# A change to a kernel

A Trainium2 kernel in Tile. Each change is traced through the code before it is run; then its result is given, and at the end why.

## The inputs

From the reference program:

~~~python
D_MODEL = 1024
BATCH = 1
SEQ = 1024
DEPTH = 2
N_HEADS = 8
N_KV_HEADS = 2
HEAD_DIM = 64
ATTN_WIDTH = N_HEADS * HEAD_DIM
KV_WIDTH = N_KV_HEADS * HEAD_DIM
WINDOW = 128
ROT_DIM = HEAD_DIM // 4
ROPE_THETA = 500000.0
HGRN_HEADS = 4
HGRN_HEAD_DIM = 128
HGRN_WIDTH = HGRN_HEADS * HGRN_HEAD_DIM
CHUNK = 64
NORM_EPS = 1e-6
MASK_VALUE = -1e30
SPLITS = (ATTN_WIDTH, KV_WIDTH, KV_WIDTH, ATTN_WIDTH,
          HGRN_WIDTH, HGRN_WIDTH, HGRN_WIDTH, HGRN_WIDTH,
          D_MODEL, D_MODEL)
IN_WIDTH = 2 * ATTN_WIDTH + 2 * KV_WIDTH + 4 * HGRN_WIDTH + 2 * D_MODEL
kernel_name = 'hybrid_swa_sink_hgrn2_gated_merge'
_drawn_inputs = setup_inputs
def setup_inputs(seed: int = 0) -> dict:
    key = jax.random.key(seed)
    ks = jax.random.split(key, 12)
    f32 = jnp.float32
    x = jax.random.normal(ks[0], (BATCH, SEQ, D_MODEL), f32)
    offsets = jax.random.randint(ks[1], (BATCH, 1), 0, 1024, dtype=jnp.int32)
    positions = (jnp.arange(SEQ, dtype=jnp.int32)[None, :] + offsets).astype(jnp.int32)
    norm_w = 1.0 + 0.02 * jax.random.normal(ks[2], (DEPTH, D_MODEL), f32)
    w_in = jax.random.normal(ks[3], (DEPTH, D_MODEL, IN_WIDTH), f32) * D_MODEL ** -0.5
    attn_sinks = 0.5 * jax.random.normal(ks[4], (DEPTH, N_HEADS), f32)
    hgrn_norm_w = 1.0 + 0.02 * jax.random.normal(ks[5], (DEPTH, HGRN_HEAD_DIM), f32)
    w_up_attn = jax.random.normal(ks[6], (DEPTH, ATTN_WIDTH, D_MODEL), f32) * ATTN_WIDTH ** -0.5
    w_up_hgrn = jax.random.normal(ks[7], (DEPTH, HGRN_WIDTH, D_MODEL), f32) * HGRN_WIDTH ** -0.5
    w_out = jax.random.normal(ks[8], (DEPTH, D_MODEL, D_MODEL), f32) * D_MODEL ** -0.5
    lb_logits = 0.1 * jax.random.normal(ks[9], (DEPTH, HGRN_WIDTH), f32)
    final_norm_w = 1.0 + 0.02 * jax.random.normal(ks[10], (D_MODEL,), f32)
    return {'x': x, 'positions': positions, 'norm_w': norm_w, 'w_in': w_in,
            'attn_sinks': attn_sinks, 'hgrn_norm_w': hgrn_norm_w, 'w_up_attn': w_up_attn,
            'w_up_hgrn': w_up_hgrn, 'w_out': w_out, 'lb_logits': lb_logits,
            'final_norm_w': final_norm_w}
def setup_inputs(seed=0):
    import zlib
    import numpy as np
    out = dict(_drawn_inputs(seed))
    spreads = {}
    factors = {'norm_w': 4.126,
     'attn_sinks': 27.08,
     'hgrn_norm_w': 6.191,
     'lb_logits': 8.0,
     'final_norm_w': 8.545}
    for name, (base, spread) in spreads.items():
        noise = np.random.default_rng([zlib.crc32(name.encode()), seed]).standard_normal(out[name].shape)
        drawn = base * np.exp(spread * noise) if base else spread * noise
        out[name] = __import__('jax').numpy.asarray(drawn.astype(out[name].dtype))
    for name, factor in factors.items():
        out[name] = (out[name] * factor).astype(out[name].dtype)
    return out
~~~

## The kernel

This version passes the check below. Parts that the changes do not touch are left out, as marked.

~~~python
import math
from contextlib import ExitStack
import numpy as np
import concourse.bass as bass
import concourse.tile as tile
from concourse import mybir
from concourse._compat import with_exitstack
F32 = mybir.dt.float32
F32R = mybir.dt.float32r
I32 = mybir.dt.int32
AF = mybir.ActivationFunctionType
ALU = mybir.AluOpType
AX = mybir.AxisListType
P = 128
T = 1024
D = 1024
DEPTH = 2
NB = T // P
KT = D // P
NH = 8
HD = 64
NHG = 4
EPS = 1e-6
THETA = 500000.0
HALF = 8
IN_W = 5376
OQ, OKV, OZ, OQH, OF, OI, OG, OGA, OGH = 0, 512, 768, 1280, 1792, 2304, 2816, 3328, 4352
NLEV = 7
NSLOT = 39
NPAIR = 15
AHEAD = (12, 11)
TURN = 9
GATE = (7, 8, 9, 10)
FILL = {14: 0, 15: 2, 16: 2, 19: 0, 21: 2, 24: 0}
@with_exitstack
def trunk_kernel(ctx, tc, x, positions, norm_w, w_in, attn_sinks, hgrn_norm_w, w_up_attn,
# ... lines 37 to 39 left out
    V, S, G, PE = nc.vector, nc.scalar, nc.gpsimd, nc.tensor
    cp = ctx.enter_context(tc.tile_pool(name="cp", bufs=1))
    wp = ctx.enter_context(tc.tile_pool(name="wp", bufs=2))
    sp = ctx.enter_context(tc.tile_pool(name="sp", bufs=NSLOT))
    ap_ = ctx.enter_context(tc.tile_pool(name="ap", bufs=2))
    st = ctx.enter_context(tc.tile_pool(name="st", bufs=3))
    hp = ctx.enter_context(tc.tile_pool(name="hp", bufs=4))
    dp = ctx.enter_context(tc.tile_pool(name="dp", bufs=1, space=bass.MemoryType.DRAM))
    pj = ctx.enter_context(tc.tile_pool(name="pj", bufs=3, space=bass.MemoryType.PSUM))
    ps = ctx.enter_context(tc.tile_pool(name="ps", bufs=5, space=bass.MemoryType.PSUM))
    def slot(shape, name, dt=F32):
        return sp.tile(shape, dt, tag="slot", name=name)
    def bank(shape, name):
        return ps.tile(shape, F32, tag="bank", name=name)
    def wait_too(ins, other):
        tc.add_manual_dep(ins.ins, other.ins.name,
                          mybir.DependencyInfo(mybir.DependencyClass.Sync, mybir.DependencyReason.DATA),
                          reason="together")
    def bcast_row(row, nm):
        t = slot([P, D], nm)
        nc.sync.dma_start(t, row.rearrange("(o d) -> o d", o=1).broadcast_to([P, D]))
        return t
# ... lines 62 to 66 left out
    junk = cp.tile([P, D], F32, name="junk")
    V.memset(junk[:, 0:1], 1.0)
    S.activation(junk[:, 0:1], junk[:, 0:1], AF.Sqrt)
    def load_x(b, L):
        xn = slot([P, D], f"x_{L}_{b}")
        nc.sync.dma_start(xn, (x[0] if L == 0 else xd)[b * P:(b + 1) * P])
        return xn
    def load_chunk(w, c0, nm, k=KT, wide=False):
        raw = slot([P, k, P], f"wr_{nm}") if wide else wp.tile([P, k, P], F32, tag="wraw", name=f"wr_{nm}", bufs=3)
        nc.sync.dma_start(raw, w[:, c0:c0 + P].rearrange("(k p) c -> p k c", p=P))
        return raw
    xns = [load_x(0, 0)]
    wt = cp.tile([P, KT], F32, name="wt")
    nc.sync.dma_start(wt, norm_w[0].rearrange("(k p) -> p k", p=P))
    xns.append(load_x(1, 0))
    ident = cp.tile([P, P], F32, name="ident")
# ... lines 83 to 86 left out
    wb = bcast_row(norm_w[0], "nw_0")
    raws += [load_chunk(w_in[0], (qkv[0][0], qkv[3][0], qkv[4][0], OGA)[j], f"p0_{j}", wide=j > 1) for j in range(2, 4)]
    xns += [load_x(b, 0) for b in range(2, NB)]
    xd = dp.tile([T, D], F32, name="xd")
    def rsqrt(ssum, n, scale, nm, root=False):
        ms = st.tile([P, NB], F32, tag="ms", name=f"ms_{nm}")[:, :n]
        V.tensor_scalar(out=ms, in0=ssum, scalar1=scale, scalar2=EPS, op0=ALU.mult, op1=ALU.add)
        y = st.tile([P, NB], F32, tag="y", name=f"y_{nm}")[:, :n]
        t = st.tile([P, NB], F32, tag="yt", name=f"yt_{nm}")[:, :n]
        if root:
            S.activation(t, ms, AF.Sqrt)
            V.reciprocal(y, t)
        else:
            yi = st.tile([P, NB], I32, tag="yi", name=f"yi_{nm}")[:, :n]
            V.tensor_scalar(out=yi, in0=ms.bitcast(I32), scalar1=1, scalar2=None, op0=ALU.logical_shift_right)
            V.tensor_scalar(out=y.bitcast(I32), in0=yi, scalar1=-1.0, scalar2=float(0x5F3759DF),
                            op0=ALU.mult, op1=ALU.add)
        for _ in range(1 if root else 3):
            V.tensor_tensor(out=t, in0=y, in1=y, op=ALU.mult)
            V.scalar_tensor_tensor(out=t, in0=t, scalar=-0.5, in1=ms, op0=ALU.mult, op1=ALU.mult)
            V.scalar_tensor_tensor(out=y, in0=t, scalar=1.5, in1=y, op0=ALU.add, op1=ALU.mult)
        return y
    def split_w(raw, nm, shape, eng=V):
        hi = wp.tile(shape, F32R, tag="whi", name=f"whi_{nm}")
        lo = wp.tile(shape, F32R, tag="wlo", name=f"wlo_{nm}")
        S.copy(hi, raw)
        eng.tensor_tensor(out=lo, in0=raw, in1=hi.bitcast(F32), op=ALU.subtract)
        return hi, lo
    def chunk(w, c0, nm, k=KT):
        return split_w(load_chunk(w, c0, nm, k), nm, [P, k, P])
    def proj3(acc, terms):
        n = len(terms)
        for i, (lh, ll, rh, rl) in enumerate(terms):
            PE.matmul(acc, lhsT=ll, rhs=rh, start=i == 0, stop=False)
            PE.matmul(acc, lhsT=lh, rhs=rl, start=False, stop=False)
            PE.matmul(acc, lhsT=lh, rhs=rh, start=False, stop=i == n - 1)
    class HT:
        def __init__(self, nm):
            self.hi = [[slot([P, 2, 512], f"hh_{nm}_{a}_{j}", F32R) for j in range(KT // 2)] for a in range(2)]
            self.lo = [[slot([P, 2, 512], f"hl_{nm}_{a}_{j}", F32R) for j in range(KT // 2)] for a in range(2)]
        def half(self, a, k):
            return self.hi[a][k // 2][:, k % 2], self.lo[a][k // 2][:, k % 2]
        def block(self, b, k):
            a, o = b // 4, (b % 4) * P
            h, l = self.half(a, k)
            return h[:, o:o + P], l[:, o:o + P]
    def norm_scale(xs, wb, nm):
        n = len(xs)
        ss = st.tile([P, NB], F32, tag="ss", name=f"ss_{nm}")[:, :n]
        for j in range(n):
            S.activation(junk, xs[j], AF.Square, accum_out=ss[:, j:j + 1])
        r = rsqrt(ss, n, 1.0 / D, nm)
        for j in range(n):
            V.scalar_tensor_tensor(out=xs[j], in0=xs[j], scalar=r[:, j:j + 1], in1=wb, op0=ALU.mult, op1=ALU.mult)
            yield xs[j]
    class Turned:
        def __init__(self, nm):
            self.t = [[slot([P, 2, 512], f"h32_{nm}_{a}_{j}") for j in range(KT // 2)] for a in range(2)]
    def norm_turn(ys, hT, hF, b0, nm):
        n = 0
        for b, y in enumerate(ys, b0):
            a, o = b // 4, (b % 4) * P
            n += 1
            for g in range(2):
                tp = bank([P, 4, P], f"tp_{nm}_{b}_{g}")
                for j in range(4):
                    k = 4 * g + j
                    PE.transpose(tp[:, j], y[:, k * P:(k + 1) * P], ident)
                for j in range(2):
                    S.copy(hF.t[a][2 * g + j][:, :, o:o + P], tp[:, 2 * j:2 * j + 2])
        a, o = b0 // 4, (b0 % 4) * P
        t = slice(o, o + n * P)
        for kp in range(KT // 2):
            S.copy(hT.hi[a][kp][:, :, t], hF.t[a][kp][:, :, t])
            V.tensor_tensor(out=hT.lo[a][kp][:, :, t], in0=hF.t[a][kp][:, :, t],
                            in1=hT.hi[a][kp][:, :, t].bitcast(F32), op=ALU.subtract)
    def combine(hF, parts, nm):
        for kp in range(2):
# ... lines 165 to 178 left out
    KS, TURNS = ((0, 1, 2, 3), (4, 5, 6, 7)), ((0, 2, 1, 3), (4, 6, 5, 7))
    def pair_first(wh, wl, hT, nm, groups, p1, res, ks=KS):
        for o, n in groups:
            acc = pj.tile([P, n], F32, tag="pj", name=f"pg_{nm}_{o}")
# ... lines 183 to 193 left out
    ORDERED = {V.engine, S.engine, PE.engine}
    def first_tokens(hT, hF, gate_half, first_chunk):
        for b in range(2):
            ss = st.tile([P, NB], F32, tag="ss", name=f"ss_n0_{b}")[:, :1]
# ... lines 198 to 201 left out
        whs = [wp.tile(shape, F32R, tag="whi", name=f"whi_p0_{j}") if j < 2 else
               slot(shape, f"wh_p0_{j}", F32R) for j in range(4)]
        wls = [wp.tile(shape, F32R, tag="wlo", name=f"wlo_p0_{j}") if j < 2 else
               slot(shape, f"wl_p0_{j}", F32R) for j in range(4)]
        def lower(j, eng):
            return eng.tensor_tensor(out=wls[j], in0=raws[j], in1=whs[j].bitcast(F32), op=ALU.subtract)
# ... lines 208 to 220 left out
        def start(j):
            its.append(gate_half(j, aw[j], [(0, 2 * P)], late, KS if j else TURNS))
        def store():
            late.pop(0)()
# ... lines 225 to 235 left out
        def turned(eng, *ks):
            for k in ks:
                dst, src, w = (hF.t[0][k // 2][:, k % 2, t], tps[k // 2][:, k % 2].rearrange("p b q -> p (b q)"),
                               wt[:, k:k + 1])
                if eng is S:
                    S.activation(dst, src, AF.Copy, scale=w)
                else:
                    V.tensor_scalar(out=dst, in0=src, scalar1=w, scalar2=None, op0=ALU.mult)
        sums = {b: st.tile([P, NB], F32, tag="ss", name=f"ss_n0_{b}")[:, :2] for b in (2, 4, 6)}
        def square(b):
            S.activation(junk, xns[b], AF.Square, accum_out=sums[b // 2 * 2][:, b % 2:b % 2 + 1])
        def weigh(b, r):
            for j in range(2):
                V.scalar_tensor_tensor(out=xns[b + j], in0=xns[b + j], scalar=r[:, j:j + 1], in1=wb, op0=ALU.mult,
                                       op1=ALU.mult)
# ... lines 251 to 274 left out
        for kp, src in enumerate(srcs):
# ... lines 276 to 278 left out
        def again(j):
            return gate_half(j, aw[j], [(2 * P, 2 * P)])
        def split_next(j):
            aw.append(first_chunk(0, j, True))
# ... lines 283 to 290 left out
        for kp, src in enumerate(srcs):
# ... lines 292 to 300 left out
    def pair(w, cols, parts, hT, nm, p1, use):
# ... lines 302 to 305 left out
        with ExitStack() as order:
# ... lines 307 to 316 left out
            h2 = wp.tile([P, 4, P], F32R, tag="whalf", name=f"wh_{nm}", bufs=1)
            l2 = wp.tile([P, 4, P], F32R, tag="wlalf", name=f"wl_{nm}", bufs=1)
            split = [S.copy(h2, a22).ins]
            split.append(V.tensor_tensor(out=l2, in0=a22, in1=h2.bitcast(F32), op=ALU.subtract).ins)
        prepared[:] = split
        def times(acc, wh, wl, rhs, start):
            for k in range(4):
                h, l = rhs(k)
                PE.matmul(acc, lhsT=wl[:, k], rhs=h, start=start and k == 0, stop=False, skip_group_check=not start)
                PE.matmul(acc, lhsT=wh[:, k], rhs=l, start=False, stop=False, skip_group_check=not start)
                PE.matmul(acc, lhsT=wh[:, k], rhs=h, start=False, stop=k == 3, skip_group_check=not start)
        def part(i):
            return lambda k: (parts[i][k // 2][0][:, k % 2], parts[i][k // 2][1][:, k % 2])
        def out(c):
            return hp.tile([P, 512], F32, tag="po", name=f"pq_{nm}_{c}")
        def add(out, in0, in1):
            V.tensor_tensor(out=out, in0=in0, in1=in1, op=ALU.add)
        def first(o, acc):
            if p1 is None:
                S.copy(o, acc)
            else:
                add(o, acc, p1)
        B = pj.tile([P, 512], F32, tag="pj", name=f"pb_{nm}")
        C = pj.tile([P, 512], F32, tag="pj", name=f"pc_{nm}")
        if p1 is None:
# ... lines 342 to 344 left out
            A = bank([P, 512], f"pa_{nm}")
# ... lines 346 to 372 left out
    def colsA(wh, wl, hT, nm, use, groups):
        for a, o, n in groups:
            acc = pj.tile([P, n], F32, tag="pj", name=f"pj_{nm}_{a}_{o}")
            terms = []
            for k in range(KT):
                h, l = hT.half(a, k)
                terms.append((wh[:, k], wl[:, k], h[:, o:o + n], l[:, o:o + n]))
            proj3(acc, terms)
            use(a, slice(o, o + n), slice(a * 512 + o, a * 512 + o + n), acc)
    H0, H1 = (0, 0, 512), (1, 0, 512)
    def projA(w, c0, hT, nm, use):
        wh, wl = chunk(w, c0, nm)
        colsA(wh, wl, hT, nm, use, [H0, H1])
    def split_slot(raw, nm, shape):
        hi = slot(shape, f"wh_{nm}", F32R)
        lo = slot(shape, f"wl_{nm}", F32R)
        S.copy(hi, raw)
        V.tensor_tensor(out=lo, in0=raw, in1=hi.bitcast(F32), op=ALU.subtract)
        return hi, lo
    def split_rows(w, c0, n, nm, first=0):
        g = 1024 // n
        res = {}
        for k in range(0, KT, g):
            raw = wp.tile([P, g, n], F32, tag="wraw", name=f"wr_{nm}_{k}", bufs=3)
            nc.sync.dma_start(raw, w[k * P:(k + g) * P, c0:c0 + n].rearrange("(k p) c -> p k c", p=P))
            hi, lo = (split_w if k < first else split_slot)(raw, f"{nm}_{k}", [P, g, n])
            for j in range(g):
                res[k + j] = (hi[:, j], lo[:, j])
        return res
    tabs = [dp.tile([P, T], F32, name=f"tabs_{i}") for i in range(2)]
    made = {}
    def constants():
        ones = cp.tile([P, 32], F32, name="ones")
        G.memset(ones, 1.0)
        side = cp.tile([P, P], F32, name="side")
        nc.sync.dma_start(side, c_side)
        upper = cp.tile([P, P], I32, name="upper")
        nc.sync.dma_start(upper, c_upper)
        never = cp.tile([P, 1], F32, name="never")
        G.memset(never, -1e30)
        mdiag = cp.tile([P, 32], F32, name="mdiag")
        nc.sync.dma_start(mdiag, c_diag)
        mlev = cp.tile([P, NLEV, 32], I32, name="mlev")
        nc.sync.dma_start(mlev, c_lev)
        freq = cp.tile([P, 1], F32, name="freq")
        nc.sync.dma_start(freq, c_freq)
        rows = P // HALF
        posi = cp.tile([P, T // rows], I32, name="posi")
        for f in range(HALF):
            nc.sync.dma_start(posi[f * rows:(f + 1) * rows], positions.rearrange("o (g e) -> (o g) e", g=rows))
        sink = cp.tile([P, DEPTH, NH], F32, name="sink")
        nc.sync.dma_start(sink, attn_sinks.rearrange("(o l) h -> o l h", o=1).broadcast_to([P, DEPTH, NH]))
        hnw = cp.tile([P, DEPTH], F32, name="hnw")
        nc.sync.dma_start(hnw, hgrn_norm_w.rearrange("l p -> p l"))
        lbl = cp.tile([P, DEPTH, NHG], F32, name="lbl")
# ... lines 428 to 430 left out
        lbm = cp.tile([P, NHG], F32, name="lbm")
        tc.keep_in_program_order(V.tensor_tensor(out=lbm, in0=lbl[:, 0], in1=lbl[:, 1], op=ALU.max))
        lbe = cp.tile([P, DEPTH, NHG], F32, name="lbe")
# ... lines 434 to 436 left out
        lbs = cp.tile([P, NHG], F32, name="lbs")
        V.tensor_tensor(out=lbs, in0=lbe[:, 0], in1=lbe[:, 1], op=ALU.add)
        V.reciprocal(lbs, lbs)
        lsm = cp.tile([P, DEPTH, NHG], F32, name="lsm")
        for l in range(DEPTH):
            V.tensor_tensor(out=lsm[:, l], in0=lbe[:, l], in1=lbs, op=ALU.mult)
        lb = cp.tile([P, DEPTH, NHG], F32, name="lb")
        V.tensor_tensor(out=lb[:, 0], in0=lsm[:, 0], in1=lsm[:, 0], op=ALU.subtract)
        lbc = cp.tile([P, NHG], F32, name="lbc")
        V.tensor_tensor(out=lbc, in0=lsm[:, 0], in1=lsm[:, 1], op=ALU.add)
        V.tensor_tensor(out=lb[:, 1], in0=lbc, in1=lsm[:, 0], op=ALU.subtract)
        oml = cp.tile([P, DEPTH, NHG], F32, name="oml")
        V.tensor_scalar(out=oml, in0=lb, scalar1=-1.0, scalar2=1.0, op0=ALU.mult, op1=ALU.add)
        made.update(lb=lb, oml=oml)
        yield
        for i in range(2):
            t = hp.tile([P, 512], F32, tag="po", name=f"tab_{i}")
# ... lines 454 to 457 left out
        posf = cp.tile(wide, F32, name="posf")
        tc.keep_in_program_order(V.tensor_copy(posf, posi))
        ang = cp.tile(wide, F32, name="ang")
        V.tensor_scalar(out=ang, in0=posf, scalar1=freq, scalar2=None, op0=ALU.mult)
        yield
        nrn = cp.tile(wide, F32, name="nrn")
        big = 1.5 * 2.0 ** 23
        V.tensor_scalar(out=nrn, in0=ang, scalar1=1.0 / (2.0 * math.pi), scalar2=None, op0=ALU.mult)
        V.tensor_scalar(out=nrn, in0=nrn, scalar1=big, scalar2=None, op0=ALU.add)
        V.tensor_scalar(out=nrn, in0=nrn, scalar1=-big, scalar2=None, op0=ALU.add)
# ... lines 468 to 478 left out
        V.tensor_scalar(out=ang, in0=ang, scalar1=3.1415925, scalar2=-3.1415925, op0=ALU.min, op1=ALU.max)
        sins = cp.tile(wide, F32, name="sins")
        S.activation(sins, ang, AF.Sin)
        S.activation(nrn, ang, AF.Sin, scale=0.5)
        V.tensor_tensor(out=nrn, in0=nrn, in1=nrn, op=ALU.mult)
        V.tensor_scalar(out=nrn, in0=nrn, scalar1=-2.0, scalar2=1.0, op0=ALU.mult, op1=ALU.add)
        V.tensor_scalar(out=ang, in0=sins, scalar1=-1.0, scalar2=None, op0=ALU.mult)
        yield
        for i, halves in enumerate(((nrn, nrn), (ang, sins))):
# ... lines 488 to 490 left out
            yield
    pairs = [tuple((qkv[j][0], j) for j in js) for js in ((0, 1), (3, 2), (4, 5))]
    pairs += [((OGA + m * P, m), (OGH + m * P, KT + m)) for m in range(KT)]
    pairs += [tuple((c + i * P, r + i) for i in (j, j + 1)) for c, r in ((OG, 2 * KT), (OZ, 0)) for j in (0, 2)]
    def first_chunk(L, m, slots):
        nm = f"p{L}_{m}"
        raw = load_chunk(w_in[L], pairs[m][0][0], nm)
        return split_slot(raw, nm, [P, KT, P]) if slots else split_w(raw, nm, [P, KT, P])
    consts = constants()
    for L in range(DEPTH):
        wi = w_in[L]
        gd = dp.tile([2 * D + 512, T], F32, name=f"gd_{L}")
        yd = [dp.tile([P, T], F32, name=f"yd_{L}_{j}") for j in range(6)]
        fqd = [[dp.tile([P, T], F32, name=f"fq_{L}_{h}_{i}") for i in range(3)] for h in range(NHG)]
        itd = dp.tile([T, 512], F32, name=f"it_{L}")
        zd, ad = (dp.tile([P, 4, T], F32, name=f"{n}d_{L}") for n in ("z", "a"))
        ksd = [[dp.tile([P, T], F32, name=f"ksd_{L}_{g}_{r}") for r in range(2)] for g in range(2)]
        qsd = [[dp.tile([P, T], F32, name=f"qsd_{L}_{j}_{r}") for r in range(2)] for j in range(4)]
        p1s = []
        def result(m, c, r, o, src, own=None):
            n = src.shape[1]
            eng = nc.gpsimd if L == 0 and len(p1s) < 6 else nc.scalar
            d = own if own is not None else hp.tile([P, n], F32, tag="po", name=f"pq_{L}_{m}_{c}_{o}")
            if m < 3:
                S.activation(d, src, AF.Copy, scale=qkv[r][1])
                eng.dma_start(yd[r][:, o:o + n], d)
            elif m < 11 or c >= OG:
                S.activation(d, src, AF.Sigmoid if r < 2 * KT else AF.Silu)
                eng.dma_start(gd[r * P:(r + 1) * P, o:o + n], d)
# ... lines 520 to 523 left out
        def gate_soon(m, w, groups):
            now = gate_half(m, w, groups)
            gate_rest()
            halves.append(now)
        def gate_rest(*more):
            for it in halves + list(more):
                next(it, None)
            halves.clear()
        def gate_half(m, w, groups, late=None, ks=KS):
# ... lines 533 to 536 left out
            def ready_one(o, n, acc):
                if late is None:
                    result(m, c, r, o, acc)
                else:
                    late.append(lambda: result(m, c, r, o, acc))
            it = pair_first(w[0], w[1], hT, f"{L}_{m}", groups, p1s[m], ready_one, ks)
            next(it)
            return it
        if L == 0:
            hT, hF = HT("0"), Turned("0")
            with tc.manual_schedule(engines=ORDERED):
                aw, half = first_tokens(hT, hF, gate_half, first_chunk)
            halves.append(half)
            aw.append(first_chunk(0, 6, False))
            gate_soon(4, aw[4], [(0, 512)])
            norm_turn(xns[4:6], hT, hF, 4, "n0_4")
            aw.append(first_chunk(0, 7, True))
            gate_soon(5, aw[5], [(0, 512)])
            norm_turn(xns[6:8], hT, hF, 6, "n0_6")
            ready = 6
        else:
            ys = list(norm_scale(xnl, wb, f"n{L}_1"))
            aw = early
            gate_soon(0, aw[0], [(0, 512)])
# ... lines 561 to 567 left out
        hd = [[dp.tile([P, 2, 512], F32, name=f"hd_{L}_{i}_{j}") for j in range(2)] for i in range(2)]
        for i, part in enumerate((hT.hi, hT.lo)):
            for j in range(2):
                nc.gpsimd.dma_start(hd[i][j], part[1][j].bitcast(F32))
        parts = [[], [], [], []]
        pieces = combine(hF, parts, f"{L}")
        ahead = AHEAD[L]
        for m in range(ready, ahead):
            if m + 2 < ahead and len(aw) == m + 2:
                aw.append(first_chunk(L, m + 2, m % 2 or m + 2 < 6 and L == 1))
            gate_soon(m, aw[m], [(0, 512)])
            next(pieces, None)
# ... lines 580 to 582 left out
        for _ in pieces:
            pass
        LO, HI = slice(0, HD), slice(HD, P)
# ... lines 586 to 590 left out
            def load(j):
                y = slot([P, T], f"y_{L}_{j}")
                nc.gpsimd.dma_start(y, yd[j])
                for r in range(2):
                    for i in range(2):
                        a = r * HD + i * HALF
                        b = r * HD + (1 - i) * HALF
                        nc.gpsimd.dma_start(o[a:a + HALF], yd[j][b:b + HALF])
                return y
# ... lines 600 to 628 left out
        for m in range(NPAIR):
            (c0, r0), (c1, r1) = pairs[m]
            def use(j, a, src, own):
                result(m, *pairs[m][j], a * 512, src, src if own else None)
                if m >= TURN:
                    next(turning, None)
# ... lines 635 to 637 left out
            if m == NPAIR - 2:
                vT, vn = slot([P, T], f"vT_{L}"), [slot([P, NB, P], f"vn_{L}")]
                nc.sync.dma_start(vT, yd[3])
        for g in range(2):
            tp = bank([P, 4, P], f"tv_{L}_{g}")
# ... lines 643 to 647 left out
        def put(h, i, t, acc, func, scale, bias=None):
            d = hp.tile([P, 512], F32, tag="po", name=f"fq_{L}_{h}_{i}_{t.start}")
            S.activation(d, acc, func, scale=scale)
            if bias is not None:
                S.activation(d, d, AF.Identity, scale=oml[:, L, h:h + 1], bias=bias)
            nc.scalar.dma_start(fqd[h][i][:, t], d)
        def forget(h, w, groups):
            def use(a, o, t, acc):
                put(h, 0, t, acc, AF.Sigmoid, 1.0, lb[:, L, h:h + 1])
                put(h, 1, t, acc, AF.Sigmoid, -1.0, 0.0)
            colsA(w[0], w[1], hT, f"f{L}_{h}", use, groups)
        def query(h, w, groups):
            def use(a, o, t, acc):
                put(h, 2, t, acc, AF.Silu, 1.0)
            colsA(w[0], w[1], hT, f"qh{L}_{h}", use, groups)
        def back(d, nm, queue):
            t = slot(list(d.shape), nm, F32R)
            queue.dma_start(t.bitcast(F32), d)
            return t
        for _ in turning:
            pass
        vd = slot([P, NB - 1, P], f"vd_{L}")
        V.tensor_tensor(out=vd, in0=vn[0][:, 1:], in1=vn[0][:, :NB - 1], op=ALU.subtract)
        ks, qs = [], []
        wis = split_rows(wi, OI, 512, f"i{L}", 4)
        for g in range(2):
# ... lines 674 to 676 left out
            if g == 0:
                for i, (part, nm) in enumerate(((hT.hi, "hi"), (hT.lo, "lo"))):
                    for j in range(2):
                        part[1][j] = back(hd[i][j], f"h{nm}_{L}_{j}", nc.sync)
        probs = {}
        def scores(b):
            nm = f"{L}_{b}"
            f = 0 if b else 1
            mx = st.tile([P, NH], F32, tag="mx", name=f"mx_{nm}")
            pr = slot([P, NH, P], f"pr_{nm}")
            qc = slice(b * P, (b + 1) * P)
            kc = slice((b - 1 + f) * P, (b + 1) * P)
            for g in range(2):
                scs = [bank([P, 2, 2, P], f"sc_{nm}_{g}_{r}") for r in range(2)]
# ... lines 691 to 705 left out
        def softmax(b):
            nm = f"{L}_{b}"
            pr, mx = probs[b]
            sm = st.tile([P, NH], F32, tag="sm", name=f"sm_{nm}")
            es = st.tile([P, NH], F32, tag="es", name=f"es_{nm}")
# ... lines 711 to 713 left out
            for h in range(NH):
                S.activation(pr[:, h], pr[:, h], AF.Exp, bias=mx[:, h:h + 1], accum_out=sm[:, h:h + 1])
            V.tensor_tensor(out=sm, in0=sm, in1=es, op=ALU.add)
            V.reciprocal(sm, sm)
            V.tensor_tensor(out=pr, in0=pr, in1=sm.unsqueeze(2).broadcast_to([P, NH, P]), op=ALU.mult)
        def turn(b):
# ... lines 720 to 733 left out
        def values(b):
            turned = [probs.pop(i) for i in (b - 1, b)]
            avs = [bank([P, 4, P], f"av_{L}_{i}") for i in (b - 1, b)]
            for i, av, pTs in zip((b - 1, b), avs, turned):
                values_of(i, av, pTs[:2], [t[2] for t in turned])
            for i, av in zip((b - 1, b), avs):
                d = hp.tile([P, 4, P], F32, tag="po", name=f"avo_{L}_{i}")
                S.copy(d, av)
                nc.scalar.dma_start(ad[:, :, i * P:(i + 1) * P], d)
        def values_of(b, av, pTs, owns):
            for g, pT in enumerate(pTs):
                for pt in ([0, 1] if b else [1]):
                    for r in range(2):
                        mm = PE.matmul(av[r * HD:(r + 1) * HD, 2 * g:2 * g + 2].rearrange("p h q -> p (h q)"),
                                  lhsT=(vd if b and pt else vn[0])[:, b - 1 if b else 0, g * HD:(g + 1) * HD],
                                  rhs=pT[:, pt, 2 * r:2 * r + 2].rearrange("p h q -> p (h q)"),
                                  start=pt == 0 or b == 0, stop=pt == 1)
                        for own in owns:
                            wait_too(mm, own)
        def before(u):
            if u > 3 and u % 2:
                turn(u - 5)
                turn(u - 4)
        def attend(u):
            if u > 3 and u % 2:
                values(u - 4)
            if 0 < u <= NB:
                scores(u - 1)
            if 1 < u <= NB + 1:
                softmax(u - 2)
        def value_part(b, kt):
            if b not in accs:
                accs[b] = pj.tile([P, 512], F32, tag="pj", name=f"pi_{L}_{b}")
            for k in kt:
                (lh, ll), (rh, rl) = hT.block(b, k), wis[k]
                PE.matmul(accs[b], lhsT=ll, rhs=rh, start=k == 0, stop=False, skip_group_check=True)
                PE.matmul(accs[b], lhsT=lh, rhs=rl, start=False, stop=False, skip_group_check=True)
                PE.matmul(accs[b], lhsT=lh, rhs=rh, start=False, stop=k == KT - 1, skip_group_check=True)
        accs = {}
        def value(b):
            for f in (range(3) if b == 0 else [b] if b > 2 else []):
                value_part(f, range(4))
            value_part(b, range(4, KT))
            acc = accs.pop(b)
            d = hp.tile([P, 512], F32, tag="po", name=f"it_{L}_{b}")
            S.copy(d, acc)
            nc.scalar.dma_start(itd[b * P:(b + 1) * P], d)
# ... lines 781 to 791 left out
        def up_load(w, m, nm):
            raw = wp.tile([P, 4, 2 * P], F32, tag="wraw", name=f"wr_{nm}", bufs=3)
            nc.sync.dma_start(raw, w[:, m * P:(m + 2) * P].rearrange("(k p) c -> p k c", p=P))
            return raw
        def up_chunk(w, m, nm):
            return split_w(up_load(w, m, nm), nm, [P, 4, 2 * P])
        def up(a, j, w, src, dst, nm, wait=False):
            for _ in up_parts(a, j, w, src, dst, nm, wait):
                pass
        def up_parts(a, j, w, src, dst, nm, wait=False):
            acc = pj.tile([P, 512], F32, tag="pj", name=f"pu_{nm}")
            c = slice(j * P, (j + 1) * P)
            for q in range(2):
                hi, lo = src[a][q]
# ... lines 806 to 816 left out
        def gate_in(c, a, nm):
            t = slot([P, 2, 512], nm)
            nc.sync.dma_start(t, gd[c * P:(c + 2) * P].rearrange("(j p) t -> p j t", p=P)[:, :, a * 512:(a + 1) * 512])
            return t
        u1 = []
        def up_attn(m, asp):
            w = up_chunk(w_up_attn[L], m, f"ua{L}_{m}")
            u1.append([slot([P, 2, 512], f"u1_{L}_{m}_{a}") for a in range(2)])
            for j in range(2):
                for a in range(2):
                    up(a, j, w, asp, u1[m // 2][a][:, j], f"ua{L}_{m + j}_{a}", True)
                    yield
# ... lines 829 to 834 left out
        def core(h):
# ... lines 836 to 838 left out
            for d, n in ((f1, 0), (R, 1), (Q, 2)):
                nc.sync.dma_start(d, fqd[h][n])
            gs = slot([P, T], f"gs_{nm}")
            def low(lv):
                for c in range(NB):
                    for q in range(4):
                        o = c * P + q * 32
                        PE.matmul(lv[q * 32:(q + 1) * 32, c], lhsT=R[:, o:o + 32], rhs=Q[:, o:o + 32],
                                  start=True, stop=True)
            tab = slot([P, T], f"tab_{nm}")
            acc = ap_.tile([P, NB, 32], F32, tag="acc", name=f"acc_{nm}", bufs=2)
            F = f1
            off = 0
            def grow_q(hh):
                n = T // (2 * hh)
                Fv = F[:, 0:2 * n].rearrange("p (n j) -> p n j", j=2)
                Qv = Q.rearrange("p (n j e) -> p n j e", j=2, e=hh)
                return [V.tensor_tensor(out=Qv[:, :, 1], in0=Qv[:, :, 1],
                                        in1=Fv[:, :, 0:1].broadcast_to([P, n, hh]), op=ALU.mult)]
            def grow_r(hh):
                nonlocal F, off
                n = T // (2 * hh)
                Fv = F[:, 0:2 * n].rearrange("p (n j) -> p n j", j=2)
                Rv = R.rearrange("p (n j e) -> p n j e", j=2, e=hh)
                grown = [V.tensor_tensor(out=Rv[:, :, 0], in0=Rv[:, :, 0],
                                         in1=Fv[:, :, 1:2].broadcast_to([P, n, hh]), op=ALU.mult)]
                Fn = acc.rearrange("p c t -> p (c t)") if hh == 2 else tab[:, off:off + n]
                last = V.tensor_tensor(out=Fn, in0=Fv[:, :, 0], in1=Fv[:, :, 1], op=ALU.mult)
                off += n if hh > 2 else 0
                F = Fn
                return grown + [last]
            def grow(hh):
                return grow_q(hh) + grow_r(hh)
# ... lines 872 to 888 left out
            for src, n, out in ((f1, 32, lvs[:, 0]), (None, 0, lvs[:, 1]), (gs, 32, near[:, :, 0:32]),
                                (pairs, 16, near[:, :, 32:48])):
                if src is None:
                    low(out)
                    continue
# ... lines 894 to 912 left out
            X = [u.rearrange("p a b -> p (a b)")[:, 0:768].rearrange("p (n e) -> p n e", e=48)
                 for u in (kn, gs.rearrange("p (a b) -> p a b", a=8))]
            Qh = [Q[:, u * 512:(u + 1) * 512].rearrange("p (n j e) -> p n j e", j=2, e=16) for u in range(2)]
            R8, Rl = junk, tab[:, 512:1024].rearrange("p (n e) -> p n e", e=32)
            Ql = [u[:, 768:1024].rearrange("p (n e) -> p n e", e=32) for u in (f1, gs)]
            for u in range(2):
# ... lines 919 to 935 left out
            F = later
# ... lines 937 to 982 left out
            it = gs.rearrange("p (c t) -> p c t", c=NB)
            nc.sync.dma_start(it, itd[:, h * P:(h + 1) * P].rearrange("(b p) c -> p b c", p=P))
            SS = R.rearrange("p (c t) -> p c t", c=NB)
            for g in range(2):
# ... lines 987 to 1000 left out
            so = st.tile([P, NB], F32, tag="so", name=f"so_{nm}")
            pos_ = []
            for g in range(2):
# ... lines 1004 to 1010 left out
                for c in range(4 * g, 4 * g + 4):
                    S.activation(kn[:, 0], ot[:, c], AF.Square, accum_out=so[:, c:c + 1])
            ro = rsqrt(so, NB, 1.0 / P, f"o{nm}")
            V.tensor_tensor(out=ot, in0=ot, in1=ro.unsqueeze(2).broadcast_to([P, NB, P]), op=ALU.mult)
            def finish_head(pin=False):
                gs = slot([P, T], f"gg_{nm}")
                nc.sync.dma_start(gs, gd[(2 * KT + h) * P:(2 * KT + h + 1) * P])
                for a in range(2):
                    if h % 2 == 0:
                        bt[a][h // 2] = slot([P, 2, 512], f"b_{L}_{a}_{h // 2}")
                    tp = bank([P, 4, P], f"tb_{nm}_{a}")
                    for j in range(4):
                        turn = PE.transpose(tp[:, j], ot[:, 4 * a + j], ident)
                        if pin and a + j == 0:
                            tc.keep_in_program_order(turn)
                    V.scalar_tensor_tensor(out=bt[a][h // 2][:, h % 2], in0=tp.rearrange("p j q -> p (j q)"),
# ... lines 1027 to 1032 left out
        def load_attn():
            a, j = divmod(len(gated), 2)
            zr, t = (slot([P, 2, 512], f"{n}r_{L}_{a}_{j}") for n in ("z", "a"))
            for d, src in ((zr, zd), (t, ad)):
                nc.sync.dma_start(d, src[:, 2 * j:2 * j + 2, a * 512:(a + 1) * 512])
            gated.append((zr, t))
        def gate_attn(asp):
            a = 0 if len(asp[0]) < 2 else 1
            j = len(asp[a])
            zr, t = gated[2 * a + j]
            tc.keep_in_program_order(V.tensor_tensor(out=t, in0=t, in1=zr, op=ALU.mult))
            asp[a].append(split_slot(t, f"a{L}_{a}_{j}", [P, 2, 512]))
# ... lines 1045 to 1061 left out
        fill = filling()
        heads, done = [core(h) for h in range(NHG)], 0
        for t in range(25):
            for h in range(NHG):
# ... lines 1066 to 1069 left out
            if t in (12, 17, 22):
                finish[done]()
                done += 1
        for _ in fill:
            pass
        finish[done](True)
        mg = [[], []]
        u2s = []
        last = L == DEPTH - 1
        def w_block(q, n):
            res = []
            for kp in (2 * q, 2 * q + 1):
                t = slot([P, 2, 512], f"wo_{L}_{n}_{kp}")
                nc.sync.dma_start(t, w_out[L][kp * 2 * P:(kp + 1) * 2 * P, n * 512:(n + 1) * 512]
                                  .rearrange("(k p) c -> p k c", p=P))
                res.append(t)
            return res
# ... lines 1087 to 1108 left out
        a11, a12, a21, a22 = mg[0][:2], mg[0][2:], mg[1][:2], mg[1][2:]
        b11, b12, b21, b22 = wo[0, 0], wo[0, 1], wo[1, 0], wo[1, 1]
        X = [pj.tile([P, 512], F32, tag="pj", name=f"px_{L}_{j}") for j in range(3)] + [bank([P, 512], f"px_{L}_3")]
        xns = []
        def sums(out, in0, in1, op):
            for o, i0, i1 in zip(out, in0, in1):
                V.tensor_tensor(out=o, in0=i0, in1=i1, op=op)
        def split_a(a, nm):
            return [split_slot(t, f"m{L}_{nm}_{i}", [P, 2, 512]) for i, t in enumerate(a)]
        def product(acc, a, w, nm, start, by_block=False, first=None):
            ws = []
            for kp in range(2):
                ws.append(w[kp] if by_block else split_w(w[kp], f"o{L}_{nm}_{kp}", [P, 2, 512]))
                for j in [] if by_block else range(4):
                    times(acc[j], a[kp], ws[kp], j, start, kp)
            for j in range(4) if by_block else []:
                first(j)
                for kp in range(2):
                    times(acc[j], a[kp], ws[kp], j, start, kp)
                yield j
        def times(acc, a, w, j, start, kp):
            for i in range(2):
                lh, ll = a[0][:, i, j * P:(j + 1) * P], a[1][:, i, j * P:(j + 1) * P]
                PE.matmul(acc, lhsT=ll, rhs=w[0][:, i], start=start and kp + i == 0, stop=False,
                          skip_group_check=not start)
                PE.matmul(acc, lhsT=lh, rhs=w[1][:, i], start=False, stop=False, skip_group_check=not start)
                PE.matmul(acc, lhsT=lh, rhs=w[0][:, i], start=False, stop=kp + i == 2, skip_group_check=not start)
        def run(*args):
            for _ in product(*args):
                pass
        ssq, weighed = {}, []
        def add(acc, a, n, done=False, js=range(4)):
            for j in js:
                b = 4 * a + j
                xn = xns[b][:, n * 512:(n + 1) * 512]
                V.tensor_tensor(out=xn, in0=acc[j], in1=xn, op=ALU.add)
                if last and done:
                    if b not in ssq:
                        ssq[b] = st.tile([P, 2], F32, tag="fs", name=f"fs_{b}", bufs=8)
                    S.activation(junk[:, n * 512:(n + 1) * 512], xn, AF.Square, accum_out=ssq[b][:, n:n + 1])
        def finish_block(b):
            V.tensor_tensor(out=ssq[b][:, 0:1], in0=ssq[b][:, 0:1], in1=ssq[b][:, 1:2], op=ALU.add)
            r = rsqrt(ssq[b][:, 0:1], 1, 1.0 / D, f"fin_{b}", True)
            for n in range(2):
                c = slice(n * 512, (n + 1) * 512)
                if n and b in weighed:
                    S.activation(xns[b][:, c], xns[b][:, c], AF.Copy, scale=r)
                else:
                    V.scalar_tensor_tensor(out=xns[b][:, c], in0=xns[b][:, c], scalar=r, in1=wb[:, c],
                                           op0=ALU.mult, op1=ALU.mult)
                nc.sync.dma_start(out[0, b * P:(b + 1) * P, c], xns[b][:, c])
        m11 = split_a(a11, "11")
        run(X, m11, b11, "1", True)
        xns += [load_x(b, L) for b in range(4)]
        m12 = split_a(a12, "12")
        Y = [bank([P, 512], f"py_{L}_{j}_0") for j in range(4)]
        run(Y, m12, b21, "2", True)
        sums(a21, a21, a22, ALU.add)
        sums(a11, a21, a11, ALU.subtract)
        sums(b11, b12, b11, ALU.subtract)
        t2 = [slot([P, 2, 512], f"t2_{L}_{i}") for i in range(2)]
        sums(t2, b22, b11, ALU.subtract)
        add(X, 0, 0)
        m = split_a(a11, "s2")
        run(X, m, t2, "6", False)
        sums(a12, a12, a11, ALU.subtract)
        add(Y, 0, 0, True)
        xns += [load_x(b, L) for b in range(4, NB)]
        m = split_a(a21, "s1")
        Y = [bank([P, 512], f"py_{L}_{j}_1") for j in range(4)]
        run(Y, m, b11, "5", True)
        add(X, 0, 1)
        if last:
            wb = bcast_row(final_norm_w, "fnw")
        else:
            wb = bcast_row(norm_w[L + 1], f"nw_{L + 1}")
            hT, hF, early = HT(f"{L + 1}"), Turned(f"{L + 1}"), []
        m = split_a(a12, "s4")
        add(Y, 1, 1)
        run(Y, m, b22, "3", False)
        sums(b12, b22, b12, ALU.subtract)
        sums(a11, a22, a11, ALU.subtract)
        m = split_a(a11, "s3")
        run(X, m, b12, "7", False)
        sums(b21, b21, t2, ALU.subtract)
        m22 = split_a(a22, "22")
        w4 = split_a(b21, "t4")
        add(Y, 0, 1, True)
        if not last:
            early.append(first_chunk(L + 1, 0, True))
            for b in range(4):
                nc.sync.dma_start(xd[b * P:(b + 1) * P], xns[b])
            norm_turn(norm_scale(xns[:4], wb, f"n{L + 1}_0"), hT, hF, 0, f"n{L + 1}_0")
        if last:
            for b in range(4):
                finish_block(b)
        for j in product(X, m22, w4, "4", False, True, lambda j: add(X, 1, 1, True, [j])):
            add(X, 1, 0, True, [j])
            if last:
                finish_block(4 + j)
            else:
                nc.gpsimd.dma_start(xd[(4 + j) * P:(5 + j) * P], xns[4 + j])
        if not last:
            early += [first_chunk(L + 1, j, True) for j in (1, 2)]
            xnl = xns[4:]
def _constants():
    p = np.arange(P)
    side = (p[:, None] <= p[None, :]).astype(np.float32)
    upper = (p[None, :] > p[:, None]).astype(np.int32)
    s, t = (p % 32)[:, None], np.arange(32)[None, :]
    diag = (s == t).astype(np.float32)
    lev = [(s // (2 * h) == t // (2 * h)) & (s % (2 * h) < h) & (t % (2 * h) >= h) for h in (1, 2, 4, 8, 16)]
    lev = lev[:1] + [lev[1] & (s % 4 == i) for i in range(2)] + lev[2:4] + [lev[4] & (s // 8 % 2 == i) for i in range(2)]
    lev = np.stack(lev, axis=1).astype(np.int32)
    freq = np.power(np.float32(THETA), -np.arange(HALF, dtype=np.float32) * np.float32(2.0 / 16)).astype(np.float32)
    return {"c_ident": np.eye(P, dtype=np.float32), "c_side": side, "c_upper": upper, "c_diag": diag, "c_lev": lev,
            "c_freq": np.repeat(freq, P // HALF)[:, None].copy()}
_INS = ["x", "positions", "norm_w", "w_in", "attn_sinks", "hgrn_norm_w", "w_up_attn", "w_up_hgrn",
        "w_out", "lb_logits", "final_norm_w"]
_OUTS = [((1, T, D), "float32")]
def kernel(**inputs):
# ... lines 1230 to 1235 left out
    for name, a in given.items():
        a = np.ascontiguousarray(a)
        arrays[f"in_{name}_dram"] = a
        args.append(nc.dram_tensor(f"in_{name}_dram", a.shape, mybir.dt.from_np(a.dtype), kind="ExternalInput").ap())
    for i, (shape, dtype) in enumerate(_OUTS):
        dt = mybir.dt.from_np(np.dtype(dtype))
        args.append(nc.dram_tensor(f"out_{i}_dram", shape, dt, kind="ExternalOutput").ap())
    with tile.TileContext(nc) as tc:
        trunk_kernel(tc, *args)
    r = _run(nc, [arrays], core_ids=[0])
    return r.results[0]["out_0_dram"]
~~~

## The check

Each version is built for the chip and then run in the instruction-level simulator with its race detector on. The run must end, and the outputs must be finite and agree with the reference within bounds. A version can fail by a data race, a semaphore race, a deadlock, NaN or inf, wrong values, a read of memory that it has not written, or a refusal by the build. The simulator fills memory that was never written with NaN and refuses most reads of bytes that still belong to an earlier tile. Tile gives a tile its slot at its first write; tiles of one tag take their slots in the order in which the code first writes them, while other ready work may be reordered; a deadlock over slots is found when the kernel is built.

## Change 1, to the kernel above

~~~diff
--- before.py
+++ after.py
@@ -1136,27 +1136,95 @@
         def run(*args):
             for _ in product(*args):
                 pass
-        ssq, weighed = {}, []
-        def add(acc, a, n, done=False, js=range(4)):
+        if last:
+            fs = st.tile([P, 3, NB], F32, tag="fs", name="fs", bufs=1)
+            fm, ft, fy = (st.tile([P, NB], F32, tag=f"f{n}", name=f"f{n}", bufs=1) for n in "mty")
+        def add(acc, a, n, js=range(4), c=None, part=None):
             for j in js:
                 b = 4 * a + j
-                xn = xns[b][:, n * 512:(n + 1) * 512]
-                V.tensor_tensor(out=xn, in0=acc[j], in1=xn, op=ALU.add)
-                if last and done:
-                    if b not in ssq:
-                        ssq[b] = st.tile([P, 2], F32, tag="fs", name=f"fs_{b}", bufs=8)
-                    S.activation(junk[:, n * 512:(n + 1) * 512], xn, AF.Square, accum_out=ssq[b][:, n:n + 1])
-        def finish_block(b):
-            V.tensor_tensor(out=ssq[b][:, 0:1], in0=ssq[b][:, 0:1], in1=ssq[b][:, 1:2], op=ALU.add)
-            r = rsqrt(ssq[b][:, 0:1], 1, 1.0 / D, f"fin_{b}", True)
-            for n in range(2):
-                c = slice(n * 512, (n + 1) * 512)
-                if n and b in weighed:
-                    S.activation(xns[b][:, c], xns[b][:, c], AF.Copy, scale=r)
-                else:
-                    V.scalar_tensor_tensor(out=xns[b][:, c], in0=xns[b][:, c], scalar=r, in1=wb[:, c],
-                                           op0=ALU.mult, op1=ALU.mult)
-                nc.sync.dma_start(out[0, b * P:(b + 1) * P, c], xns[b][:, c])
+                o, k = c or (0, 512)
+                xn = xns[b][:, n * 512 + o:n * 512 + o + k]
+                V.tensor_tensor(out=xn, in0=acc[j][:, o:o + k], in1=xn, op=ALU.add)
+                if part is not None:
+                    S.activation(junk[:, n * 512 + o:n * 512 + o + k], xn, AF.Square, scale=D ** -0.5,
+                                 accum_out=fs[:, part, b:b + 1])
+        def mean(b, i, j):
+            V.scalar_tensor_tensor(out=fm[:, b], in0=fs[:, i, b], scalar=EPS, in1=fs[:, j, b], op0=ALU.add,
+                                   op1=ALU.add)
+        def square_root(b):
+            S.activation(ft[:, b], fm[:, b], AF.Sqrt)
+        def root(b, n):
+            V.reciprocal(fy[:, b], ft[:, b])
+            if n == 1:
+                V.tensor_scalar(out=ft[:, b], in0=fm[:, b], scalar1=fy[:, b], scalar2=fy[:, b], op0=ALU.mult,
+                                op1=ALU.mult)
+            else:
+                V.tensor_tensor(out=ft[:, b], in0=fy[:, b], in1=fy[:, b], op=ALU.mult)
+                V.tensor_tensor(out=ft[:, b], in0=ft[:, b], in1=fm[:, b], op=ALU.mult)
+            V.scalar_tensor_tensor(out=fy[:, b], in0=ft[:, b], scalar=-3.0, in1=fy[:, b], op0=ALU.add, op1=ALU.mult)
+        def piece(b, n):
+            c = slice(n * 512, (n + 1) * 512)
+            return xns[b][:, c], wb[:, c], out[0, b * P:(b + 1) * P, c]
+        def scaled(b, n):
+            t, w, d = piece(b, n)
+            V.scalar_tensor_tensor(out=t, in0=t, scalar=fy[:, b:b + 1], in1=w, op0=ALU.mult, op1=ALU.mult)
+            nc.sync.dma_start(d, t)
+        def weigh(b, n):
+            t, w, _ = piece(b, n)
+            V.tensor_tensor(out=t, in0=t, in1=w, op=ALU.mult)
+        def scaled_weighed(b, n):
+            t, _, d = piece(b, n)
+            S.activation(t, t, AF.Copy, scale=fy[:, b:b + 1])
+            nc.sync.dma_start(d, t)
+        def end():
+            one = [slice(b, b + 1) for b in range(NB)]
+            add(Y, 0, 1, part=1)
+            w4 = split_a(b21, "t4")
+            mean(slice(0, 4), 0, 1)
+            square_root(slice(0, 4))
+            root(slice(0, 4), 4)
+            for j in range(4):
+                scaled(j, 0)
+                add(X, 1, 1, [j], part=1)
+                scaled(j, 1)
+            weigh(4, 1)
+            def last_product(j, o, n):
+                for kp in range(2):
+                    times(X[j][:, o:o + n], m22[kp], [t[:, :, o:o + n] for t in w4[kp]], j, False, kp)
+            last_product(0, 0, 512)
+            add(X, 1, 0, [0], part=0)
+            weigh(5, 1)
+            mean(one[4], 0, 1)
+            square_root(one[4])
+            last_product(1, 0, 512)
+            add(X, 1, 0, [1], part=0)
+            root(one[4], 1)
+            scaled(4, 0)
+            scaled_weighed(4, 1)
+            weigh(6, 1)
+            mean(one[5], 0, 1)
+            square_root(one[5])
+            last_product(2, 0, 512)
+            add(X, 1, 0, [2], part=0)
+            root(one[5], 1)
+            scaled(5, 0)
+            scaled_weighed(5, 1)
+            weigh(7, 1)
+            mean(one[6], 0, 1)
+            square_root(one[6])
+            last_product(3, 0, 256)
+            add(X, 1, 0, [3], (0, 256), part=0)
+            root(one[6], 1)
+            V.tensor_tensor(out=fs[:, 1, one[7]], in0=fs[:, 0, one[7]], in1=fs[:, 1, one[7]], op=ALU.add)
+            last_product(3, 256, 256)
+            add(X, 1, 0, [3], (256, 256), part=2)
+            scaled(6, 0)
+            mean(one[7], 1, 2)
+            square_root(one[7])
+            scaled_weighed(6, 1)
+            root(one[7], 1)
+            scaled_weighed(7, 1)
+            scaled(7, 0)
         m11 = split_a(a11, "11")
         run(X, m11, b11, "1", True)
         xns += [load_x(b, L) for b in range(4)]
@@ -1172,7 +1240,7 @@
         m = split_a(a11, "s2")
         run(X, m, t2, "6", False)
         sums(a12, a12, a11, ALU.subtract)
-        add(Y, 0, 0, True)
+        add(Y, 0, 0, part=0 if last else None)
         xns += [load_x(b, L) for b in range(4, NB)]
         m = split_a(a21, "s1")
         Y = [bank([P, 512], f"py_{L}_{j}_1") for j in range(4)]
@@ -1180,6 +1248,8 @@
         add(X, 0, 1)
         if last:
             wb = bcast_row(final_norm_w, "fnw")
+            S.activation(fm, fm, AF.Sqrt)
+            S.activation(wb, wb, AF.Copy, scale=-0.5)
         else:
             wb = bcast_row(norm_w[L + 1], f"nw_{L + 1}")
             hT, hF, early = HT(f"{L + 1}"), Turned(f"{L + 1}"), []
@@ -1192,23 +1262,19 @@
         run(X, m, b12, "7", False)
         sums(b21, b21, t2, ALU.subtract)
         m22 = split_a(a22, "22")
-        w4 = split_a(b21, "t4")
-        add(Y, 0, 1, True)
-        if not last:
+        if last:
+            with tc.manual_schedule(engines=ORDERED):
+                end()
+        else:
+            w4 = split_a(b21, "t4")
+            add(Y, 0, 1)
             early.append(first_chunk(L + 1, 0, True))
             for b in range(4):
                 nc.sync.dma_start(xd[b * P:(b + 1) * P], xns[b])
             norm_turn(norm_scale(xns[:4], wb, f"n{L + 1}_0"), hT, hF, 0, f"n{L + 1}_0")
-        if last:
-            for b in range(4):
-                finish_block(b)
-        for j in product(X, m22, w4, "4", False, True, lambda j: add(X, 1, 1, True, [j])):
-            add(X, 1, 0, True, [j])
-            if last:
-                finish_block(4 + j)
-            else:
+            for j in product(X, m22, w4, "4", False, True, lambda j: add(X, 1, 1, [j])):
+                add(X, 1, 0, [j])
                 nc.gpsimd.dma_start(xd[(4 + j) * P:(5 + j) * P], xns[4 + j])
-        if not last:
             early += [first_chunk(L + 1, j, True) for j in (1, 2)]
             xnl = xns[4:]
 def _constants():
~~~

### Trace

1. The hunks, in order.
 - Hunk 1, helpers. It removes `ssq`, `weighed` and `finish_block`. Under `if last:` it makes `fs` [P, 3, NB] and `fm, ft, fy` [P, NB] in pool `st`, with tags "fs", "fm", "ft", "fy" and `bufs=1`. `add` gains a column range `c` and a `part`. New helpers are `mean`, `square_root`, `root`, `piece`, `scaled`, `weigh`, `scaled_weighed` and `end`.
 - Hunk 2: `add(Y, 0, 0, part=0 if last else None)`.
 - Hunk 3: under `if last`, `S.activation(fm, fm, AF.Sqrt)` and `S.activation(wb, wb, AF.Copy, scale=-0.5)`.
 - Hunk 4: the last layer's tail becomes `end()` inside `tc.manual_schedule(engines=ORDERED)`; the other layer keeps the old generator loop.

2. `add` and `fs`. For `last`, L = 1. The first call with a part, `add(Y, 0, 0, part=0)`, runs j = 0..3: b = 0..3, xn = `xns[b][:, 0:512]`, `acc[j][:, 0:512]`. `accum_out=fs[:, 0, b:b + 1]` is [P, 1]. With `scale=D ** -0.5`, Square gives x²/1024, so the accumulator is one half's share of the mean square. `xns[0..3]` was loaded before, by `load_x(b, L) for b in range(4)`. Does any later reader of `fs` meet an unwritten column? Parts 0 and 1 of b = 0..3 come from this call and `add(Y, 0, 1, part=1)`. Part 1 of b = 4..7 comes from `add(X, 1, 1, [j], part=1)`. Part 0 of b = 4, 5, 6 comes from `add(X, 1, 0, [j], part=0)`, and `mean(one[4], 0, 1)` follows it. For b = 7, part 0 holds columns 0:256 and part 2 columns 256:512. `fs[:, 1, one[7]]` becomes part 0 plus part 1, and `mean(one[7], 1, 2)` adds part 2. Every `fs` read has a writer.

3. The arithmetic of `root`. `mean` gives m = share + EPS + share. `square_root` gives ft = sqrt(m), and the reciprocal gives y. Then ft = m·y², and fy = (m·y² − 3)·y. Newton's step is y·(1.5 − 0.5·m·y²), which is −0.5·(m·y² − 3)·y. The factor −0.5 is in `wb` through hunk 3's Copy. `scaled` multiplies by fy and `wb`; `weigh` then `scaled_weighed` multiplies by `wb` and then by fy. Both halves therefore carry the factor once. For b = 4 both `weigh(4, 1)` and `scaled_weighed(4, 1)` act on half 1, and `scaled(4, 0)` on half 0; b = 5, 6 and 7 follow the same pattern. Blocks 0..3 use `scaled` on both halves. The values are right.

4. The last product in PSUM. `last_product(0, 0, 512)` runs kp = 0, 1 with `start=False`, accumulating on X[0], as the removed `product(..., "4", False, True, ...)` did. Its `first(j)` read of X for half 1 is now `add(X, 1, 1, [j], part=1)`, issued for all four banks before the first product, so the old content is consumed first. For j = 3 the bank is written in columns 0:256, read by `add(X, 1, 0, [3], (0, 256), part=0)`, then written in 256:512. Can TensorE write that bank while VectorE reads it? The Trainium skill makes two engines on one bank and quadrant a collision even at disjoint columns. Tile orders accesses of two engines to one bank of a tensor, so the second half waits for the read. No `start=True` occurs there, so no bit is cleared.

5. Operand shapes of the split: `[t[:, :, o:o + n] for t in w4[kp]]` gives [P, 2, 256] pieces, and `w[0][:, i]` is [P, 256], against `acc` [P, 256]. `lh` is [P, 128]. These agree. Under `last`, `w4` is local to `end`, made by `split_a(b21, "t4")` before its first use. `Y`, `X`, `m22` and `wb` are all bound before `end()` is called.

6. Order inside `manual_schedule`. V, S and PE follow the written order. `square_root(one[4])` on S waits for `mean(one[4], 0, 1)` on V, which waits for the Square that precedes it on S and for `last_product(0, ...)` on PE. `root(one[4], 1)` waits for that Sqrt. Every wait points to an earlier written line, so the printed lines form no cycle.

7. The slot count. `w4` still takes `split_slot` slots as before. The new `st` tiles take 96 + 32 + 32 + 32 bytes per partition, while the eight `fs_{b}` buffers go away. The change in size is tiny.

8. Hunk 3's table warm-up. `S.activation(fm, fm, AF.Sqrt)` has `fm` as both output and input. Who writes `fm` before it? The tile is created in hunk 1, in printed lines. Between there and hunk 3 the printed calls are `run`, `load_x`, `split_a`, `sums` and `add`. None names `fm`: `add` writes `xns`, `junk` and `fs`. The first write of `fm` by `mean` is `mean(slice(0, 4), 0, 1)` inside `end()`, which comes after hunk 3. The left-out lines 1087 to 1108 precede the tile's creation, so they cannot write it under that name.

9. Is there an initialising line of the kind the kernel uses for its first warm-up? There, `V.memset(junk[:, 0:1], 1.0)` precedes `S.activation(junk[:, 0:1], junk[:, 0:1], AF.Sqrt)`. Hunk 3 has no counterpart. The tag "fm" has `bufs=1` and one tile, so no earlier tile of that tag left data there. The Sqrt reads all 8 columns on 128 partitions of a tile that nothing has written, which the simulator fills with NaN.

10. Does the unwritten data reach the output? `mean` overwrites `fm[:, 0:4]` and then columns 4..7 one by one before each `square_root`, and `ft` is written fresh. So the NaN would not survive into `out`. The offence is the read itself, whatever its result, and the check names it. No engine order can help, since no writer exists earlier.

11. The remaining places. `S.activation(wb, wb, AF.Copy, scale=-0.5)` reads what `bcast_row(final_norm_w, "fnw")` loaded, and Tile orders the two. In the non-last branch, `add(Y, 0, 1)` and the lambda drop the `True`, which had no effect when `last` was false.

12. Weighing. The accumulations, Newton factor, bank ordering and schedule hold on the printed lines. One fault is certain on every schedule: `S.activation(fm, fm, AF.Sqrt)` reads `fm` before any write. The forecast is a stop on a read of unwritten memory; a report worded as NaN on the way is the lesser possibility.

Verdict before the run: it reads memory that it has not written, or goes out of bounds (chance of passing: 4 in 100).

### Result

The version read memory that it had not written, or went out of bounds.

~~~text
RuntimeError: Attempt to read data for sbuf tensor fm_11870 (id: 1321) accessed memory that's uninitialized
~~~

## Trying a fix

Steps 8 and 9 found this fault: `fm_11870` in the message is the tile `fm`, and the uninitialized read is the warm-up `S.activation(fm, fm, AF.Sqrt)`. A repair can write all eight columns first, as `V.memset(junk[:, 0:1], 1.0)` writes what the kernel's first warm-up reads.

~~~diff
--- before.py
+++ after.py
@@ -1249,4 +1249,5 @@
         if last:
             wb = bcast_row(final_norm_w, "fnw")
+            V.memset(fm, 1.0)
             S.activation(fm, fm, AF.Sqrt)
             S.activation(wb, wb, AF.Copy, scale=-0.5)
~~~

The memset covers [P, NB], so the warm-up reads only ones, and Tile orders it before the Sqrt and the later `mean` writes after it. No tile or slot is added. The other reads of `fs`, `ft` and `fy` each have an earlier writer. What remains is a second fault in `end()`, such as a slot deadlock under the manual schedule or a bound missed, which the early stop could have hidden. Chance of passing: 88 in 100.

The patched version passed the check.

The pass confirms that the memset gives the warm-up Sqrt a written input and that no second fault was hidden in the simulator's run; the patched version was not run on a chip. The patch gives the refused read a written input. The Sqrt's result is thrown away with or without the memset, so the outputs do not depend on it and the patch only quiets the check. It adds one write of `fm` and the order that this write needs, and gives up no part of the change.

## Why change 1 failed

The rule that decides the case is the check's own: a read of memory that was never written can fail the version, even where the result is thrown away. It comes from the stated check, not from a skill page. Before the change no `fm` existed, and the kernel's one printed warm-up had its memset in front.

On a chip only the checker's objection would be at stake (not run): `mean` overwrites all eight columns (0 to 3 together, then 4, 5, 6 and 7 singly) before any `square_root` or `root` reads them, so the garbage result reaches no output. The Trainium skill's page on ScalarE activation tables gives NaN and infinities fixed special results per function.

The trace in hindsight. The forecast of the trace was right. Steps 8 and 9 decided it and their findings hold, and step 10 rightly kept the harmless result apart from the refused read. Step 8's list of printed calls is incomplete: it leaves out `bank`, `slot` and `bcast_row`, none of which names `fm`, so its finding stands. The numbers of step 7 hold: 96 bytes for `fs` and 32 for each of `fm`, `ft` and `fy`. The patched version differs by only the memset, so its pass supports, in the simulator, the closings of steps 2 to 7 on `fs`, the −0.5 factor, the split bank and the schedule.

To carry over. When a change adds an instruction that reads a freshly made tile, a warm-up included, look for an earlier write of all that it reads, even if its result is thrown away.
